# A change to a kernel

A Trainium2 kernel in raw Bass. Each change is traced through the code before it is run; then its result is given, and at the end why.

## The inputs

From the reference program:

~~~python
D_MODEL = 2048
BATCH = 1
SEQ = 256
DEPTH = 1
MIX_WIDTH = D_MODEL
GROUP_WIDTH = MIX_WIDTH // 4
HEAD_DIM = 128
N_HEADS_PER_MIXER = GROUP_WIDTH // HEAD_DIM
CHUNK = 128
SHORT_CONV = 3
CONFORMER_CONV = 31
POOL_WINDOWS = (2, 4, 8, 16)
POOL_GROUP = GROUP_WIDTH // len(POOL_WINDOWS)
D_FF = ((8 * D_MODEL // 3 + 255) // 256) * 256
PLE_DIM = 256
EPS = 1e-6
A_COLS = 2 * GROUP_WIDTH
B_COLS = 3 * GROUP_WIDTH
C_COLS = 2 * GROUP_WIDTH
D_COLS = GROUP_WIDTH
IN_COLS = A_COLS + B_COLS + C_COLS + D_COLS
N_MIXERS = 4
N_SWA = (DEPTH + 3) // N_MIXERS
N_RWKV = (DEPTH + 2) // N_MIXERS
N_MLSTM = (DEPTH + 1) // N_MIXERS
N_FOX = DEPTH // N_MIXERS
SWA_HEAD_DIM = 64
SWA_HEADS = D_MODEL // SWA_HEAD_DIM
SWA_KV_HEADS = SWA_HEADS // 8
SWA_GROUP = SWA_HEADS // SWA_KV_HEADS
SWA_WIDTH = SWA_HEADS * SWA_HEAD_DIM
SWA_KV_WIDTH = SWA_KV_HEADS * SWA_HEAD_DIM
SWA_IN = 2 * SWA_WIDTH + 2 * SWA_KV_WIDTH
SWA_WINDOW = 128
SWA_BLOCK = 128
REL_BUCKETS = 32
RWKV_N_MIX = 6
def setup_inputs(seed=0):
    out = dict(first_inputs(seed))
    for name, value in second_inputs(seed + 1).items():
        if name != "x":
            out[name + "_2"] = value
    return out
def setup_inputs(seed=0):
    import zlib
    import numpy as np
    out = dict(_drawn_inputs(seed))
    spreads = {}
    factors = {'sgu_ln_g': 5.931,
     'sgu_ln_b': 8.0,
     'sgu_b': 4.144,
     'cf_conv_b': 4.358,
     'cf_ln_g': 3.477,
     'cf_ln_b': 8.0,
     'norm_ple_g': 7.846,
     'rel_bias_2': 2.821,
     'swa_norm_2': 4.48,
     'swa_q_gain_2': 8.0,
     'swa_k_gain_2': 8.0,
     'swa_sinks_2': 32.509}
    for name, (base, spread) in spreads.items():
        noise = np.random.default_rng([zlib.crc32(name.encode()), seed]).standard_normal(out[name].shape)
        drawn = base * np.exp(spread * noise) if base else spread * noise
        out[name] = __import__('jax').numpy.asarray(drawn.astype(out[name].dtype))
    for name, factor in factors.items():
        out[name] = (out[name] * factor).astype(out[name].dtype)
    return out
~~~

## The kernel

This version passes the check below. Parts that the changes do not touch are left out, as marked.

~~~python
import numpy as np
from contextlib import ExitStack
import concourse.bass as bass
import concourse.mybir as mybir
F32 = mybir.dt.float32
F32R = mybir.dt.float32r
ALU = mybir.AluOpType
ACT = mybir.ActivationFunctionType
AX = mybir.AxisListType.X
P = 128
D = 2048
S = 256
T = S // P
CW = 512
# ... lines 15 to 49 left out
PROJ_UNIT, OUT_UNIT = 8, 12
WOVEN = [(0, c) for c in range(6)] + [(1, c) for c in range(6)] + [(0, 6), (0, 7), (1, 6), (1, 7)]
DOWN = WOVEN + [(d, c) for d in (2, 3) for c in range(8)]
TAIL = [(0, c) for c in range(4)] + [(1, c) for c in range(4)] + [(0, 4), (0, 5), (1, 4), (1, 5)]
TAIL += [(d, c) for d in (2, 3) for c in range(6)]
class Block:
    def __init__(self, unit, plan, **at):
        self.unit, self.plan, self.at = unit, plan, at
        self.raw, self.quads = START[unit], [p[1] for p in plan if p[0] == "g"]
        self.loads = []
        for p in plan:
            self.loads += {"n": [p], "g": [p, ("u", p[-1])]}.get(p[0], [])
    def split(self, *p):
        return self.v0 + self.plan.index(p)
    def last(self, role):
        return self.v0 + max(i for i, p in enumerate(self.plan) if p[:2] == ("n", role) or p[0] in ("gts", "u")[role])
def plain(role, *chunks):
    return [("n", role, c) for c in chunks]
def quad(kind, q):
    return [(kind, q)]
PAIR_PLAN = plain(0, 4, 3) + quad("g", 0) + plain(1, 4) + quad("g", 1) + quad("g", 2) + quad("u", 0) + quad("t", 0)
PAIR_PLAN += quad("s", 0) + plain(1, 5) + quad("u", 1) + plain(0, 6, 5) + quad("t", 1) + quad("s", 1) + quad("u", 2)
PAIR_PLAN += quad("t", 2) + quad("s", 2) + plain(0, 7) + plain(1, 7, 3, 6)
DOWN_PLANS = [plain(0, 2, 4) + plain(1, 3) + plain(0, 3) + quad("g", 0) + quad("u", 0) + quad("g", 1) + quad("t", 0)
              + quad("s", 0) + plain(1, 2) + quad("u", 1) + plain(0, 5) + quad("t", 1) + quad("s", 1)
              + plain(1, 4) + plain(0, 7, 6) + plain(1, 7, 6, 5),
              plain(0, 3, 2) + quad("g", 0) + quad("u", 0) + plain(0, 4) + quad("t", 0) + quad("g", 1) + plain(0, 5, 7)
# ... lines 77 to 87 stand in the diff
           3: dict(hidden=1, turn=2, m1=12, sums_high=17, mix=19, gate=20, sums_low=21, low=21, silu=21, put=9, fetch=12,
                   **SUMS)}
DOWN_AT = [dict(hidden=1, turn=3, low=13, m1=14, mix=15, mixed_gate=16, bank=18, mixed_up=19, put=9, fetch=11),
           dict(add=1, m1=11, mix=16, mixed_up=17, mixed_gate=19, bank=19)]
TRIPLES, PAIRS_OF_DOWN = 3, 2
SO_PLANS = [plain(0, 2, 3) + plain(1, 2, 3) + quad("g", 0) + quad("u", 0) + plain(0, 4) + quad("t", 0) + plain(0, 5)
            + quad("s", 0) + quad("g", 1) + quad("u", 1) + plain(1, 4) + quad("t", 1) + quad("s", 1)
            + plain(1, 5) + plain(0, 6, 7) + plain(1, 6, 7),
            plain(0, 3, 2) + quad("g", 0) + quad("u", 0) + plain(0, 4) + quad("t", 0) + quad("g", 1) + plain(0, 5, 7)
            + quad("u", 1) + quad("s", 0) + plain(0, 6) + quad("t", 1) + quad("s", 1) + plain(1, 2, 3, 4, 5, 6, 7)]
SO_AT = [dict(scale=2, turn=4, gated=12, high=14, low=14, m1=13, mix=17, mixed_gate=18, mixed_up=19, bank=19, put=10, fetch=10),
         dict(add=1, m1=11, mix=16, mixed_gate=17, mixed_up=18, bank=19)]
PAIR = {0: Block(FFN_UNIT, FIRST_PLAN, **FIRST_AT)}
for _m in range(1, PAIRS):
    PAIR[_m] = Block(PAIR_UNIT[_m], PAIR_PLAN, **(PAIR_AT[1] if _m > 7 and _m % 4 else PAIR_AT[_m % 4]))
DOWNS = [[Block(DOWN_UNIT[_r] + 2 * _e, DOWN_PLANS[_e], **DOWN_AT[_e]) for _e in range(2)] for _r in range(2)]
OUT_PAIRS = [Block(SO_UNIT + 2 * _e, SO_PLANS[_e], **SO_AT[_e]) for _e in range(2)]
BLOCKS = sorted(list(PAIR.values()) + DOWNS[0] + DOWNS[1] + OUT_PAIRS, key=lambda b: b.raw)
def split_order():
    order, s = [], 0
    starts = {b.raw: b for b in BLOCKS}
    while s < CHUNKS:
        if s not in starts:
            order.append(("n", s, s))
            s += 1
            continue
        b = starts[s]
# ... lines 115 to 135 left out
for _block in BLOCKS:
    if "summed" in _block.at:
# ... lines 138 to 141 left out
for _block in BLOCKS:
    for _q, _i in _block.at.get("summed", {}).items():
# ... lines 144 to 179 left out
T_FFN, T_HID, T_PLE, T_SWA, T_K, T_OG = 0, 4, 15, 19, 22, 23
def low_count(n):
    return n + 1 - (n >= T_K)
# ... lines 183 to 203 left out
def build(nc, x, p, norm_mix_g, w_in, sgu_ln_g, sgu_ln_b, sgu_w, sgu_b, sc_conv_w, cf_conv_w,
# ... lines 205 to 217 left out
    with ExitStack() as ctx:
        def sb(name, shape, dt=F32):
            return ctx.enter_context(nc.sbuf_tensor(name, shape, dt))
        def bank(name):
            return ctx.enter_context(nc.psum_tensor(name, [P, 512], F32))
        def sem(name):
            return ctx.enter_context(nc.semaphore(name))
# ... lines 225 to 236 left out
        resid = sb("resid", [P, T, D])
        wide = sb("wide", [P, T, D])
        gates = sb("gates", [P, 4, CW])
        tile = [gates[:].rearrange("p i n -> p (i n)")[:, 1024 * i:1024 * (i + 1)] for i in range(2)]
        tile += [sb(f"tile{i}", [P, 1024]) for i in range(2, 4)]
        with ExitStack() as first:
            y_sums_hi, y_sums_lo = (first.enter_context(nc.sbuf_tensor(n, [P, TRIPLES, 4, P], F32R))
                                    for n in ("y_sums_hi", "y_sums_lo"))
# ... lines 245 to 336 left out
        turned = sem("turned")
# ... lines 338 to 341 left out
        blocks_out = sem("blocks_out")
        turned_hi = sem("turned_hi")
        turned_lo = sem("turned_lo")
        stored = sem("stored")
        y_sums = sem("y_sums")
        y_sums_high = sem("y_sums_high")
# ... lines 348 to 450 left out
        def _(sp_):
            def load(s, view, k, col):
                if s >= RAW:
                    wait_raw_read(sp_, s - RAW)
                sp_.dma_start(w_raw[:, s % RAW], view[:, bass.ds(k, CK), bass.ds(col, CW)]).then_inc(
                    raw_in[s % RAW], 16)
            def move(n, freed=None):
                if freed is not None:
                    sp_.wait_ge(turned, 64 * n)
                    sp_.wait_ge(turned_lo, low_count(freed))
                put(n)
                fetch(n)
            def put(n):
                sp_.wait_ge(blocks_done, n + 1)
                sp_.dma_start(parked[:, :], turn_buffers(n)[0]).then_inc(blocks_out, 16)
            def from_quarters(dst, scratch, landed):
                blocks = scratch.rearrange("(q j) (r m) -> r j q m", q=4, r=4)
                for r in range(4):
                    sp_.dma_start(dst[32 * r:32 * (r + 1)].rearrange("p (q m) -> p q m", q=4), blocks[r]).then_inc(landed, 16)
            def fetch(n):
                sp_.wait_ge(blocks_out, 16 * (n + 1))
                from_quarters(turn_buffers(n)[1], parked, turned)
            def proj(j):
                return wide[:, :, CW * j:CW * (j + 1)], parked_w[j].rearrange("p (t n) -> p t n", t=T)
            def put_proj(j):
                wait_left(sp_, PROJ_UNIT + j)
                sp_.dma_start(proj(j)[1], proj(j)[0]).then_inc(proj_out, 16)
            def fetch_proj(j):
                wait_low(sp_, SPLITS.index(("s",) + BY_DMA[-1]))
                sp_.dma_start(proj(j)[0], proj(j)[1]).then_inc(proj_in, 16)
            def put_mixed(i):
                sp_.wait_ge(mix_blocks, i + 1)
                sp_.dma_start(parked_m[i][:, :], mixed[i % 2]).then_inc(mix_out, 16)
            def fetch_mixed(i):
                sp_.wait_ge(mix_out, 16 * (i + 1))
                from_quarters(mixed[i % 2], parked_m[i], mixed_in)
            def put_probs(n):
                sp_.wait_ge(p_blocks, n + 1)
                sp_.dma_start(parked_p[n % 4][:, :], prob[n % 4][:]).then_inc(p_out[n % 4], 16)
            def fetch_probs(n):
                sp_.wait_ge(p_out[n % 4], 16 * (n // 4 + 1))
                from_quarters(prob[n % 4], parked_p[n % 4], p_in[n % 4])
            for c in range(8):
                cols = slice(S * c, S * (c + 1))
                sp_.dma_start(resid[:, :, cols], x_v[:, :, cols]).then_inc(x_in[c], 16)
                load(c, win_v, CK * c, CW * IN_ORDER[0])
            for dst, src in small_loads:
                sp_.dma_start(dst, src).then_inc(params_in, 16)
            for u in range(1, 8):
                for c in range(8):
                    load(START[u] + c, win_v, CK * c, CW * IN_ORDER[u])
                    if 8 * u + c in (28, 44, 52):
                        put_mixed((28, 44, 52).index(8 * u + c))
                    if 8 * u + c in (30, 46, 54):
                        fetch_mixed((30, 46, 54).index(8 * u + c))
            for j in range(NG):
                load(START[PROJ_UNIT + j], wpp_v, 0, CW * j)
            for j in range(NG):
                for c in range(8):
                    load(START[OUT_UNIT + j] + c, wout_v, OUT_ROWS[c], CW * j)
                    if j >= 2 and c == 4:
                        move(T_FFN + j - 2)
                    if (j, c) in ((1, 3), (1, 7), (2, 7), (3, 3)):
                        put_proj(((1, 3), (1, 7), (2, 7), (3, 3)).index((j, c)))
            def load_block(b, of_role, row, col_of_role, n=None):
                for i, p in enumerate(b.loads):
                    role = int(p[0] == "u" or p[:2] == ("n", 1))
                    load(b.raw + i, of_role[role], row + CK * p[-1], col_of_role[role])
                    if i == b.at.get("put"):
                        put(n)
                    if i == b.at.get("fetch"):
                        fetch(n)
            b = PAIR[0]
# ... lines 524 to 531 stand in the diff
                for e in range(2):
                    load_block(DOWNS[r][e], (wd_v, wd_v), r * KT, (CW * 2 * e, CW * (2 * e + 1)), T_HID + 4 * r + 3)
                for m in range(4 * r + 4, min(4 * r + 8, PAIRS)):
                    load_block(PAIR[m], (wg_v, wu_v), 0, (CW * m, CW * m), T_HID + m - 1)
            for n, (d, c) in enumerate(TAIL):
                load(START[DOWN_UNIT[2]] + n, wd_v, 2 * KT + CK * c, CW * d)
                if n == 12:
                    move(T_HID + PAIRS - 1)
                if n in (3, 6, 9, 16):
                    fetch_proj((3, 6, 9, 16).index(n))
                if n == 22:
                    move(T_PLE)
            for n, (j, c) in enumerate(DOWN):
                load(START[PLE_UNIT] + n, wpg_v, CK * c, CW * j)
                if n == 0:
                    move(T_PLE + 1, freed=T_PLE - 1)
                if n == 6:
                    move(T_PLE + 2, freed=T_PLE)
                if n == 12:
                    move(T_PLE + 3, freed=T_PLE + 1)
                if n == 26:
                    move(T_SWA, freed=T_PLE + 2)
                if n == 28:
                    move(T_SWA + 1, freed=T_PLE + 3)
            for s in range(BY_ACT[0]):
                v, c = divmod(s, 8)
                load(ATT + s, swi_v, CK * c, CW * SWA_ORDER[v])
                if s == 4:
                    move(T_SWA + 2, freed=T_SWA)
            put(T_K)
            fetch(T_K)
# ... lines 563 to 566 left out
            put(T_OG)
            fetch_probs(9)
            fetch(T_OG)
# ... lines 570 to 572 left out
            put(T_OG + 1)
            fetch_probs(11)
            fetch(T_OG + 1)
            for e, b in enumerate(OUT_PAIRS):
                for i, p in enumerate(b.loads):
                    role = int(p[0] == "u" or p[:2] == ("n", 1))
                    load(b.raw + i, swo_v, CK * p[-1], CW * (2 * e + role))
                    if e == 0 and i == 5:
                        put(T_OG + 2)
                    if e == 0 and i == 6:
                        fetch(T_OG + 2)
                    if i == b.at.get("put"):
                        put(T_OG + 3)
                    if i == b.at.get("fetch"):
                        fetch(T_OG + 3)
            for j in range(NG - 1):
                wait_left(sp_, SO_UNIT + j)
                sp_.dma_start(out_v[:, :, CW * j:CW * (j + 1)], resid[:, :, CW * j:CW * (j + 1)]).then_inc(stored, 16)
            for t in range(T):
                sp_.wait_ge(last_sums, t + 1)
                sp_.dma_start(out_v[:, t, 3 * CW:], resid[:, t, 3 * CW:]).then_inc(stored, 16)
            sp_.wait_ge(stored, 16 * (NG - 1 + T))
        @block.gpsimd
        def _(pool):
            pool.memset(ident[:], 0.0).then_inc(consts, 1)
            pool.memset(minus_half[:], -0.5).then_inc(consts, 1)
            pool.wait_ge(consts, 2)
            pool.affine_select(out=ident[:], in_=ident[:], compare_op=ALU.not_equal, fill=1.0, base=0,
                               pattern=[[-1, P]], channel_multiplier=1).then_inc(consts, 1)
            pool.wait_ge(consts, 3)
            pool.memset(tile[4][32:33, 896:928], 1.0).then_inc(consts, 1)
            pool.wait_ge(consts, 4)
            pool.wait_ge(x_in[3], 16)
            for dst, src in other_loads:
                pool.dma_start(dst, src).then_inc(late_in, 16)
            pool.wait_ge(late_in, 16 * len(other_loads))
            causal = tile[6][:, 0:512].rearrange("p (h n) -> p h n", h=4)
            pool.affine_select(out=causal, in_=causal, compare_op=ALU.is_ge, fill=0.0, base=0,
                               pattern=[[0, 4], [-1, P]], channel_multiplier=1).then_inc(masked, 1)
            def rsqrt(k, src, n, scale):
                pool.wait_ge(want, k + 1)
                pool.tensor_scalar(eps_ms[:, k, 0:n], src, scale, EPS, ALU.mult, ALU.add).then_inc(eps_done, 1)
                pool.wait_ge(eps_done, k + 1)
                pool.tensor_tensor(rs[:, k, 0:n], eps_ms[:, k, 0:n], minus_half[:, 0:n], ALU.pow).then_inc(got, 1)
            rsqrt(R_X, ms[:, R_X, 0:T], T, 1.0 / D)
            pool.wait_ge(bias_sb, 1)
            pool.dma_start(bias_rows, tile[4][0:32, 512:896]).then_inc(bias_out, 16)
# ... lines 620 to 626 stand in the diff
                               accum_op=ALU.add).then_inc(tops_added[i % 2], 16)
            rsqrt(R_PLE, ms[:, R_PLE, 0:T], T, 1.0 / D)
            pool.dma_start(big[:, :], final_norm_g.rearrange("(l n) -> l n", l=1).partition_broadcast(P)).then_inc(bias_in, 16)
            rsqrt(R_FIN, ms[:, R_FIN, 0:T], T, 1.0 / D)
            rsqrt(R_SWA, ssq_x1[:], T, 1.0 / D)
            def load_bias(g):
                src = bass.AP(bias_rows.tensor, g * HG * 3 * P, [[1, P], [3 * P, HG], [1, 2 * P]])
                pool.dma_start(bias_of(g), src).then_inc(bias_tile[g % 3], 16)
            def weights_low(i):
                s = POOL_LOW[i]
                v = OWN[s]
                pool.wait_ge(hi_ready, v + 1)
                pool.tensor_tensor(w_lo[:, v % SPL], w_raw[:, s % RAW], w_hi[:, v % SPL].bitcast(F32),
                                   ALU.subtract).then_inc(low_by_pool, 1)
            pool.wait_ge(x1_ready, 1)
            pool.wait_ge(bias_out, 16)
            load_bias(0)
            wait_left(pool, PLE_UNIT + 3)
            load_bias(1)
            load_bias(2)
            rsqrt(R_K, ms[:, R_K, 0:8], 8, 1.0 / HD)
            for g in range(4):
                wait_left(pool, SWA_UNIT + 1 + g)
                pool.tensor_tensor(tile[5][:], tile[1][:], tile[1][:], ALU.mult).then_inc(q_squares, 1)
                if g:
                    weights_low(3 * g - 2)
                rsqrt(R_Q + g, ms[:, R_Q + g, :], 16, 1.0 / HD)
# ... lines 654 to 662 left out
        def _(act):
# ... lines 664 to 670 left out
            def split_high(v):
# ... lines 672 to 681 left out
                if kind == "u":
                    act.activation(w_hi[:, v % SPL, 1], w_raw[:, s % RAW, 1], ACT.Copy).then_inc(hi_ready, 1)
                else:
                    src = sums_of(v) if kind in "ts" else w_raw[:, s % RAW]
                    act.activation(w_hi[:, v % SPL], src, ACT.Copy).then_inc(hi_ready, 1)
            def copy_tops(b, q):
# ... lines 688 to 695 left out
                act.activation(weight_sums(g, u)[:, 1:3], w_raw[:, g % RAW:g % RAW + 2, 0],
                               ACT.Copy).then_inc(tops_copied, 1)
# ... lines 698 to 703 left out
            def high(h, dst, gains=None, halves=2):
                for i in range(halves):
                    wait_half(act, h + i)
                    if gains is None:
                        last = act.activation(dst[:, 2 * i:2 * i + 2], half_tile(h + i), ACT.Copy)
                    else:
                        for k in range(2):
                            last = act.activation(dst[:, 2 * i + k], half_tile(h + i)[:, k], ACT.Copy,
                                                  scale=gains[:, 2 * i + k:2 * i + k + 1])
                    last.then_inc(feat_hi, 1)
            def turned_high(n, dst, gains=None):
                act.wait_ge(turned, 64 * (n + 1))
                src, dst = turned_tile(n), quarters(dst)
                if gains is None:
                    last = act.activation(dst, src, ACT.Copy)
                else:
                    for k in range(4):
                        last = act.activation(dst[:, k], src[:, k], ACT.Copy, scale=gains[:, k:k + 1])
                last.then_inc(turned_hi, 1)
            def ffn_turned_high(j):
                turned_high(T_FFN + j, yh[:, 4 * j:4 * j + 4], vec[:, V_FFN + 4 * j:V_FFN + 4 * j + 4])
# ... lines 725 to 728 left out
            def keys():
                act.wait_ge(turned, 64 * (T_K + 1))
                for t in range(T):
                    last = act.activation(quarters(feat(3))[:, :, t], turned_tile(T_K)[:, :, t], ACT.Copy)
                last.then_inc(turned_hi, 1)
            def copy(h, dst, scale=1.0):
                for i in range(2):
                    wait_half(act, h + i)
                    act.activation(dst[:, 512 * i:512 * (i + 1)], tp[(h + i) % 2][:], ACT.Copy,
                                   scale=scale).then_inc(tp_left["a"], 1)
            def copy_mixed(i, dst):
                act.wait_ge(mixed_in, 64 * (i + 1))
                for t in range(T):
                    last = act.activation(quarters(dst)[:, :, t], mixed_tile(i)[:, :, t], ACT.Copy)
                last.then_inc(mix_copied, 1)
            def conv_product(lag):
# ... lines 745 to 749 left out
                for f in range(4):
                    src, w_, _ = conv_operands(lag, f)
                    last = act.activation(lag_tile[n % 2][:, f, lag:S], src, ACT.Copy, scale=w_)
                last.then_inc(lag_product, 1)
            def square(row, j, junk=6):
                if row or j:
                    act.wait_ge(squares, 8 * row + 2 * j)
                for t in range(T):
                    act.activation(tok(junk)[:, t], resid[:, t, CW * j:CW * (j + 1)], ACT.Square,
# ... lines 759 to 762 left out
            act.activation(rden[:, 11, :], minus_half[:, 0:8], ACT.Copy)
            for u in range(8):
                for c in range(8):
                    s = START[u] + c
                    if s == 0:
                        act.wait_ge(raw_in[0], 16)
                        act.activation(w_hi[:, 0, 0], w_raw[:, 0, 0], ACT.Copy).then_inc(w0_half, 1)
                        act.activation(w_hi[:, 0, 1], w_raw[:, 0, 1], ACT.Copy).then_inc(hi_ready, 1)
# ... lines 771 to 779 left out
                    if (u, c) == (1, 5):
                        wait_half(act, H_INIT + 1)
                        act.activation(hh[:, 12:14], half_tile(H_INIT + 1), ACT.Copy).then_inc(feat_hi, 1)
                        act.wait_ge(bias_psum, 1)
                        act.activation(tile[4][0:32, 512:896], sp[0][0:32, 0:384], ACT.Copy).then_inc(bias_sb, 1)
# ... lines 785 to 788 left out
                    if (u, c) == (3, 3):
                        wait_left(act, U_A)
                        take(U_H, tok(2), ACT.Copy, rx)
# ... lines 792 to 794 left out
                    if (u, c) == (5, 3):
                        wait_left(act, U_CG)
                        take(U_BG, tok(2), ACT.Copy, rx)
                    if (u, c) == (6, 2):
                        act.wait_ge(gated_conv, 1)
                        act.activation(hh[:, 0:4], feat(5), ACT.Copy).then_inc(mix_hi, 1)
                    if (u, c) == (6, 3):
                        act.wait_ge(mix_blocks, M_SC + 1)
                        take(U_D, tok(3), ACT.Copy, rx)
# ... lines 804 to 812 left out
                split(START[PROJ_UNIT + j])
            act.wait_ge(conv, 4 * TAPS)
            take(U_U, tok(3), ACT.Gelu_apprx_tanh, rx)
            take(PROJ_UNIT, wide_v[:, :, 0:CW], ACT.Copy, 1.0)
            for j in range(NG):
                for c in range(8):
                    split(START[OUT_UNIT + j] + c)
                    if j == 0 and c < 3:
                        take(PROJ_UNIT + 1 + c, wide_v[:, :, CW * (c + 1):CW * (c + 2)], ACT.Copy, 1.0)
                    if (j, c) == (0, 1):
                        wait_half_left(act, H_PO + 1)
                        for i in range(2):
                            wait_half(act, H_CN + i)
                            for k in range(2):
                                f = 2 * i + k
                                last = act.activation(feat(6)[:, f], half_tile(H_CN + i)[:, k], ACT.Silu,
                                                      bias=vec[:, V_LB + f:V_LB + f + 1],
                                                      scale=vec[:, V_LG + f:V_LG + f + 1])
                            last.then_inc(tp_left["a"], 1)
                        wait_half_left(act, H_CN + 1)
                        act.activation(hh[:, 12:16], feat(6), ACT.Copy).then_inc(mix_hi, 1)
                    if (j, c) == (0, 3):
                        high(H_OA, hh[:, 8:12])
                    if j and c == 4:
                        wait_left(act, OUT_UNIT + j - 1)
                        if j == 1:
                            act.wait_ge(mix_ready, 2)
# ... lines 840 to 847 stand in the diff
            def copy_m1(b):
                act.wait_ge(used, b.split("g", b.quads[-1]) + 1)
                if b.no == 1:
                    act.wait_ge(y_sums_low, 1)
                act.activation(gates[:, 0], tp[0][:], ACT.Copy).then_inc(m1_copied, 1)
            def gate(m):
                act.wait_ge(gate_sum, m + 1)
                for t in range(T):
                    last = act.activation(tok(0)[:, t], tok(0)[:, t], ACT.Silu, scale=rf[:, t:t + 1])
                last.then_inc(silu_done, 1)
            def h_sums_to_high(r):
                act.wait_ge(h_sums, 4 * r + 4)
                act.activation(h_sums_hi[:], h_wide[:], ACT.Copy).then_inc(h_sums_high, 1)
            def pair(m):
                b = PAIR[m]
                for i in range(len(b.plan)):
# ... lines 864 to 872 stand in the diff
                        wait_left(act, OUT_UNIT + 3)
                        square(1, 3, junk=7)
                    if i == b.at.get("low3"):
                        ffn_turned_high(3)
                    if i == b.at.get("sums_high"):
                        h_sums_to_high(m // 4)
                    if i == b.at.get("low"):
                        hidden_high(m - 1)
                    if i == b.at["m1"]:
                        copy_m1(b)
                    if i == b.at["silu"]:
                        if m == 0:
                            act.wait_ge(got, R_FFN + 1)
                        gate(m)
            def down(r, e):
                b = DOWNS[r][e]
                for i in range(len(b.plan)):
                    split_high(b.v0 + i)
                    if i == b.at.get("low"):
                        hidden_high(4 * r + 3)
                    if i == b.at["m1"]:
                        copy_m1(b)
            for m in range(4):
                pair(m)
            for r in range(2):
                for e in range(2):
                    down(r, e)
# ... lines 900 to 943 left out
            def keep_output(g, r):
# ... lines 945 to 949 left out
                act.activation(dst.rearrange("p k (q n) -> p k q n", q=4), src, ACT.Copy).then_inc(tp_left["a"], 1)
            def og_high(g):
                act.wait_ge(og_ready, g + 1)
                q = slice(4 * g, 4 * g + 4)
                act.activation(oh[:, q], out_t[:, q], ACT.Copy).then_inc(turned_hi, 1)
            for v in range(9):
                for c in range(8):
# ... lines 957 to 969 left out
                    if (v, c) in ((0, 7), (1, 0)):
                        t = v
                        act.wait_ge(x1_ready, 5)
                        act.activation(wide[:, t], resid[:, t], ACT.Square,
                                       accum_out=ssq_x1[:, t:t + 1]).then_inc(squares, 1)
                    if (v, c) == (1, 3):
                        act.wait_ge(prod, 2)
                        take(SWA_UNIT, tok(0), ACT.Copy, rr)
# ... lines 978 to 983 left out
                    if c == 3 and 2 <= v <= 5:
                        if v > 2:
                            act.wait_ge(q_squares, v - 2)
                        take(SWA_UNIT + v - 1, tok(1), ACT.Copy, rr)
# ... lines 988 to 1005 left out
            for e, b in enumerate(OUT_PAIRS):
                for i in range(len(b.plan)):
# ... lines 1008 to 1015 left out
                    if i == b.at["m1"]:
                        copy_m1(b)
        @block.vector
        def _(dve):
# ... lines 1020 to 1079 left out
            def turned_low(n, dst, hi, gains=None):
# ... lines 1081 to 1089 left out
                last.then_inc(turned_lo, 1)
            def ffn_turned_low(j):
                q = slice(4 * j, 4 * j + 4)
                turned_low(T_FFN + j, yl[:, q], yh[:, q], vec[:, V_FFN + 4 * j:V_FFN + 4 * j + 4])
# ... lines 1094 to 1099 left out
            def add_resid(u, j):
                wait_unit(dve, u)
                for t in range(T):
                    cols = resid[:, t, CW * j:CW * (j + 1)]
                    last = dve.tensor_tensor(cols, acc[u % 2][t], cols, ALU.add)
                last.then_inc(left["d"], 1)
            def request(k, count):
# ... lines 1107 to 1132 left out
            for u in range(8):
                for c in range(8):
# ... lines 1135 to 1148 left out
                    if (u, c) == (1, 0):
                        request(R_X, 8)
# ... lines 1151 to 1270 left out
            def sum_y(i):
                y_ = gates[:, 0:TRIPLES].rearrange("p q (k t n) -> p q k t n", k=2, t=T)
                a11, a12, a21, a22 = y_[:, :, 0, 0], y_[:, :, 1, 0], y_[:, :, 0, 1], y_[:, :, 1, 1]
                if i:
                    dve.wait_ge(y_sums, i)
                if i == 0:
                    dve.wait_ge(turned_lo, T_FFN + 2)
                    k = slice(0, CK * TRIPLES)
                    dve.tensor_tensor(gates[:, 0:TRIPLES].rearrange("p q (k n) -> p (q k) n", k=2), yh[:, k].bitcast(F32),
                                      yl[:, k].bitcast(F32), ALU.add).then_inc(y_sums, 1)
                if i == 1:
                    dve.tensor_tensor(a22, a21, a22, ALU.subtract).then_inc(y_sums, 1)
                if i == 2:
                    dve.tensor_tensor(a21, a11, a21, ALU.subtract).then_inc(y_sums, 1)
                if i == 3:
                    dve.tensor_tensor(a11, a22, a11, ALU.subtract).then_inc(y_sums, 1)
                if i == 4:
                    dve.tensor_tensor(a12, a12, a11, ALU.add).then_inc(y_sums, 1)
            for j in range(NG):
                for c in range(8):
                    split(START[OUT_UNIT + j] + c)
                    if (j, c) == (0, 0):
                        wait_left(dve, U_U)
                        dve.wait_ge(sgu_sum, 1)
                        for t in range(T):
                            for h in range(4):
                                cols = slice(P * h, P * (h + 1))
                                last = dve.scalar_tensor_tensor(tok(5)[:, t, cols], sp[t][:, cols],
                                                                vec[:, V_SB + h:V_SB + h + 1], tok(3)[:, t, cols],
                                                                ALU.add, ALU.mult)
                        last.then_inc(oa_ready, 1)
                    if (j, c) == (0, 2):
                        dve.wait_ge(mix_hi, 2)
                        dve.tensor_tensor(hl[:, 12:16], feat(6), hh[:, 12:16].bitcast(F32), ALU.subtract).then_inc(mix_ready, 1)
                    if (j, c) == (0, 3):
                        low(H_OA, hl[:, 8:12], hh[:, 8:12])
                    if j and c == 3:
                        add_resid(OUT_UNIT + j - 1, j - 1)
                    if j and c == 4:
                        wait_left(dve, OUT_UNIT + j - 1)
# ... lines 1311 to 1318 stand in the diff
                b, up = PAIR[m], tok(1)
                wait_unit(dve, b.unit + 1)
                dve.wait_ge(mixed_up, 3 * b.no)
                dve.tensor_tensor(gates[:, 2:4], acc_pair[(b.unit + 1) % 2][:], gates[:, 2:4], ALU.add).then_inc(left["d"], 1)
                wait_left(dve, b.unit + 1)
                dve.wait_ge(silu_done, m + 1)
                for t in range(T):
                    last = dve.scalar_tensor_tensor(up[:, t], up[:, t], rf[:, t:t + 1], tok(0)[:, t], ALU.mult, ALU.mult)
                last.then_inc(up_sum, 1)
            def turn_hidden(m):
                dve.wait_ge(up_sum, m + 1)
                turn(T_HID + m, tok(1))
            def hidden_low(m):
                q = slice(4 * (m % 4), 4 * (m % 4) + 4)
                turned_low(T_HID + m, hl[:, q], hh[:, q])
            def mix(b):
                m5, m6, m7 = tp[1][:], sp[0][:], sp[1][:]
                dve.wait_ge(used, b.v0 + max(b.plan.index(p) for p in b.plan if p[0] == "s") + 1)
                dve.wait_ge(m1_copied, b.no)
                dve.tensor_tensor(gates[:, 2], m6, gates[:, 0], ALU.add).then_inc(mixed_up, 1)
                dve.wait_ge(mixed_up, 3 * b.no - 2)
                dve.tensor_tensor(gates[:, 1], m7, gates[:, 2], ALU.add).then_inc(mixed_up, 1)
                dve.wait_ge(mixed_up, 3 * b.no - 1)
                dve.tensor_tensor(gates[:, 2:4], m5.unsqueeze(1).to_broadcast([P, 2, CW]), gates[:, 1:3][:, ::-1],
                                  ALU.subtract).then_inc(mixed_up, 1)
            def sum_gate(b):
                wait_unit(dve, b.unit)
                dve.wait_ge(mixed_up, 3 * b.no)
                dve.tensor_tensor(gates[:, 0:2], acc_pair[b.unit % 2][:], gates[:, 0:2], ALU.add).then_inc(left["d"], 1)
                wait_left(dve, b.unit)
                dve.engine_nop().then_inc(gate_sum, 1)
            def columns(d):
                return resid[:, :, CW * d:CW * (d + 1)]
            def add_mixed_gate(b, d):
# ... lines 1353 to 1355 left out
                dve.tensor_tensor(columns(d), gates[:, 0:2], columns(d), ALU.add).then_inc(mixed_added, 1)
            def add_mixed_up(b, d):
                dve.wait_ge(mixed_up, 3 * b.no)
                dve.tensor_tensor(columns(d), gates[:, 2:4], columns(d), ALU.add).then_inc(mixed_added, 1)
            def add_bank(b, d, after):
                wait_unit(dve, b.unit + d % 2)
                dve.wait_ge(mixed_added, after)
                dve.tensor_tensor(columns(d), acc_pair[(b.unit + d) % 2][:], columns(d), ALU.add).then_inc(left["d"], 1)
            def sum_h(r):
                if r < 2:
                    a_ = turn_buffers(T_HID + 4 * r)[1].rearrange("p (q c k t n) -> p c k t q n", q=4, c=2, k=2, t=T)
                    into = h_wide[:].rearrange("p c (k t) (q n) -> p c k t q n", k=2, q=4)
                else:
                    a_ = out_t[:, 0:4].rearrange("p (c k) (t n) -> p c k t n", c=2, t=T)
                    into = h_wide[:].rearrange("p c (k t) n -> p c k t n", k=2)
                    dve.wait_ge(og_ready, 1)
                a11, a12, a21, a22 = a_[:, :, 0, 0], a_[:, :, 1, 0], a_[:, :, 0, 1], a_[:, :, 1, 1]
                s2, s4, s3, s1 = into[:, :, 0, 0], into[:, :, 1, 0], into[:, :, 0, 1], into[:, :, 1, 1]
                dve.tensor_tensor(s1, a21, a22, ALU.subtract).then_inc(h_sums, 1)
                dve.tensor_tensor(s3, a11, a21, ALU.subtract).then_inc(h_sums, 1)
                dve.wait_ge(h_sums, 4 * r + 1)
                dve.tensor_tensor(s2, s1, a11, ALU.subtract).then_inc(h_sums, 1)
                dve.wait_ge(h_sums, 4 * r + 3)
                dve.tensor_tensor(s4, a12, s2, ALU.add).then_inc(h_sums, 1)
            def h_sums_to_low(r):
                dve.wait_ge(h_sums_high, r + 1)
                dve.tensor_tensor(h_sums_lo[:], h_wide[:], h_sums_hi[:].bitcast(F32), ALU.subtract).then_inc(h_sums_low, 1)
            def pair(m):
# ... lines 1384 to 1390 stand in the diff
                    if i == b.at.get("low2"):
                        ffn_turned_low(2)
                    if i == b.at.get("resid"):
                        add_resid(OUT_UNIT + 3, 3)
                    if i == b.at.get("turned"):
                        wait_left(dve, OUT_UNIT + 3)
                        turn(T_FFN + 3, resid[:, :, 3 * CW:])
                    if i == b.at.get("request"):
                        request(R_FFN, 16)
                    if i == b.at.get("low3"):
                        ffn_turned_low(3)
                    if i == b.at.get("hidden"):
                        hidden(m - 1)
                    if i == b.at.get("add"):
                        add_bank(DOWNS[m // 4 - 1][1], 3, 4 * (m // 4 - 1) + 4)
                    if i == b.at.get("sums"):
                        sum_h(m // 4)
                    if i == b.at.get("turn"):
                        turn_hidden(m - 1)
                    if i == b.at.get("sums_low"):
                        h_sums_to_low(m // 4)
                    if i == b.at["mix"]:
                        mix(b)
                    if i == b.at["gate"]:
                        sum_gate(b)
                    if i == b.at.get("low"):
                        hidden_low(m - 1)
            def down(r, e):
                b, n = DOWNS[r][e], 2 * (2 * r + e)
                gate_first = b.at["mixed_gate"] <= b.at["mixed_up"]
                for i in range(len(b.plan)):
# ... lines 1422 to 1430 left out
                    if i == b.at["mix"]:
                        mix(b)
# ... lines 1433 to 1445 left out
            for n in range(len(TAIL)):
# ... lines 1447 to 1456 left out
                if n in (14, 16, 22):
                    d = (14, 16, 22).index(n)
                    wait_left(dve, DOWN_UNIT[2] + d)
                    turn(T_PLE + d, resid[:, :, CW * d:CW * (d + 1)])
                if n in (19, 22):
                    ple_turned_low((19, 22).index(n))
            def add_gated(j):
# ... lines 1464 to 1467 left out
                cols = resid[:, :, CW * j:CW * (j + 1)]
                dve.tensor_tensor(cols, cols, tok(0), ALU.add).then_inc(x1_ready, 1)
            for n in range(len(DOWN)):
# ... lines 1471 to 1474 left out
                if n == 4:
                    wait_left(dve, PLE_UNIT - 1)
                    turn(T_PLE + 3, resid[:, :, 3 * CW:])
                if n == 5:
                    request(R_PLE, 24)
# ... lines 1480 to 1483 left out
                if n in (18, 20, 28):
                    j = (18, 20, 28).index(n)
                    dve.wait_ge(x1_ready, j + 1)
                    turn(T_SWA + j, resid[:, :, CW * j:CW * (j + 1)])
# ... lines 1488 to 1539 left out
            def gated(g):
                wait_half_left(dve, H_PV[g, 2])
                dve.wait_ge(turned, 64 * (T_OG + g + 1))
# ... lines 1543 to 1547 left out
            def og_low(g):
                dve.wait_ge(turned_hi, T_OG + g + 1)
                q = slice(4 * g, 4 * g + 4)
                dve.tensor_tensor(ol[:, q], out_t[:, q], oh[:, q].bitcast(F32), ALU.subtract).then_inc(turned_lo, 1)
            for v in range(9):
                for c in range(8):
# ... lines 1554 to 1558 left out
                    if (v, c) == (0, 5):
                        low(H_SWA, hl[:, 12:16], hh[:, 12:16], gfs[:, 12:16])
                        request(R_FIN, 32)
                    if (v, c) == (0, 6):
                        dve.wait_ge(got, R_FIN + 1)
                        dve.wait_ge(bias_in, 16)
                        for t in range(T):
                            last = dve.scalar_tensor_tensor(resid[:, t], resid[:, t], rs[:, R_FIN, t:t + 1], big[:],
# ... lines 1567 to 1622 left out
            for e, b in enumerate(OUT_PAIRS):
                n = 8 + 2 * e
                for i in range(len(b.plan)):
# ... lines 1626 to 1638 left out
                    if i == b.at["mix"]:
                        mix(b)
# ... lines 1641 to 1647 left out
            for t in range(T):
                dve.wait_ge(last_bank, t + 1)
                cols = resid[:, t, 3 * CW:]
                dve.tensor_tensor(cols, acc[(SO_UNIT + 3) % 2][t], cols, ALU.add).then_inc(last_sums, 1)
        @block.tensor
        def _(pe):
# ... lines 1654 to 1698 left out
            def turn_x(c):
                pe.wait_ge(x_in[c], 16)
                free(H_X + c)
                for k in range(2):
                    for t in range(T):
                        f = CK * c + k
                        last = pe.transpose(half_tile(H_X + c)[:, k, P * t:P * (t + 1)],
                                            resid[:, t, P * f:P * (f + 1)], ident[:])
# ... lines 1707 to 1801 left out
            def block(b, xh, xl, sums_hi, sums_lo, before, by_bank=None):
                gate_, up = acc[b.unit % 2], acc[(b.unit + 1) % 2]
                m1, m5, m6, m7 = tp[0][:], tp[1][:], sp[0][:], sp[1][:]
                products = {"n0": [gate_[0], gate_[1]] * CK, "n1": [up[0], up[1]] * CK,
                            "g": [m1, gate_[0]], "u": [up[0]], "t": [m7, m6], "s": [m5, gate_[1]]}
# ... lines 1807 to 1825 left out
                for i, p in enumerate(b.plan):
# ... lines 1827 to 1841 left out
                    if kind == "g":
                        product(m1, tokens(q, 0, 0), v, 0)
# ... lines 1844 to 1855 left out
            def pair(m):
                def before(i, p):
                    if m == 0:
                        if i == 0:
                            pe.wait_ge(turned_lo, T_FFN + 2)
                        if p == ("n", 0, 4):
                            pe.wait_ge(turned_lo, T_FFN + 3)
                        if p == ("n", 0, 6):
                            pe.wait_ge(turned_lo, T_FFN + 4)
                        if p == ("u", 0):
                            pe.wait_ge(y_sums_low, 1)
                block(PAIR[m], yh, yl, y_sums_hi, y_sums_lo, before)
            def down(r, e):
                b = DOWNS[r][e]
                late = min(i for i, p in enumerate(b.plan) if p[0] == "n" and p[-1] >= 6)
                def before(i, p):
                    if e == 0 and i == 0:
                        pe.wait_ge(turned_lo, T_HID + 4 * r + 3)
                    if e == 0 and i == late:
                        pe.wait_ge(turned_lo, T_HID + 4 * r + 4)
# ... lines 1876 to 1885 left out
            for n, (d, c) in enumerate(TAIL):
                if n == 0:
                    pe.wait_ge(turned_lo, T_HID + PAIRS - 1)
                if n == 8:
                    pe.wait_ge(turned_lo, T_HID + PAIRS)
                chunk(START[DOWN_UNIT[2]] + n, DOWN_UNIT[2] + d, c, hh, hl)
            for n, (j, c) in enumerate(DOWN):
                if j == 0 and c in (0, 2, 4, 6):
                    pe.wait_ge(turned_lo, T_PLE + c // 2 + 1)
# ... lines 1895 to 1925 left out
            for v in range(9):
                for c in range(8):
                    u = SWA_UNIT + v
                    if v == 0 and c in (0, 2, 4):
                        pe.wait_ge(turned_lo, T_SWA + c // 2 + 1)
# ... lines 1931 to 1933 left out
                    if (v, c) == (0, 2):
                        pe.wait_ge(x1_ready, 4)
                        to_features(H_SWA, resid[:, :, 3 * CW:])
# ... lines 1937 to 1951 left out
            def before_out(i, p):
                if i == 0:
                    pe.wait_ge(turned_lo, low_count(T_OG + 1))
                if p == ("n", 0, 4):
                    pe.wait_ge(turned_lo, low_count(T_OG + 2))
                if p == ("n", 0, 6):
                    pe.wait_ge(turned_lo, low_count(T_OG + 3))
# ... lines 1959 to 1987 left out
~~~

## The check

Each version is built for the chip and then run in the instruction-level simulator with its race detector on. The run must end, and the outputs must be finite and agree with the reference within bounds. A version can fail by a data race, a semaphore race, a deadlock, NaN or inf, wrong values, a read of memory that it has not written, or a refusal by the build. The simulator fills memory that was never written with NaN and refuses most reads of bytes that still belong to an earlier tile.

## Change 1, to the kernel above

~~~diff
--- before.py
+++ after.py
@@ -77,11 +77,11 @@
               + quad("u", 1) + quad("s", 0) + plain(1, 5) + quad("t", 1) + quad("s", 1)
               + plain(1, 7, 4, 2) + plain(0, 6) + plain(1, 6, 3)]
 SUMS = dict(copied={1: [0], 5: [1], 10: [2]}, summed={0: 5, 1: 11, 2: 14})
-FIRST_PLAN = plain(0, 3) + plain(1, 3) + quad("g", 0) + quad("g", 1) + plain(0, 4) + quad("g", 2) + quad("u", 0)
-FIRST_PLAN += quad("t", 0) + quad("s", 0) + plain(1, 4) + quad("u", 1) + plain(0, 5) + quad("t", 1) + quad("s", 1)
-FIRST_PLAN += quad("u", 2) + plain(0, 6) + quad("t", 2) + quad("s", 2) + plain(0, 7) + plain(1, 5, 6, 7)
-FIRST_AT = dict(low2=2, resid=3, turned=4, request=5, low3=12, m1=12, mix=20, gate=20, silu=21,
-                copied={1: [0], 5: [1], 9: [2]}, summed={0: 5, 1: 11, 2: 14})
+FIRST_PLAN = plain(0, 2) + plain(1, 2) + plain(0, 3) + plain(1, 3) + quad("g", 0) + quad("g", 1) + quad("u", 0)
+FIRST_PLAN += plain(0, 4) + quad("t", 0) + quad("s", 0) + plain(1, 4) + quad("u", 1) + plain(0, 5) + quad("t", 1)
+FIRST_PLAN += quad("s", 1) + plain(1, 5) + plain(0, 6, 7) + plain(1, 6, 7)
+FIRST_AT = dict(resid=1, turned=2, low2=3, request=3, low3=11, m1=13, mix=18, gate=19, silu=19,
+                copied={2: [0], 5: [1]}, summed={0: 6, 1: 11})
 PAIR_AT = {0: dict(add=1, m1=12, mix=19, gate=20, silu=21, **SUMS),
            1: dict(hidden=1, turn=2, m1=12, mix=19, gate=20, low=21, silu=21, put=9, fetch=12, **SUMS),
            2: dict(hidden=1, sums=4, turn=5, m1=12, mix=19, gate=20, low=21, silu=21, put=10, fetch=13, **SUMS),
@@ -524,8 +524,12 @@
             for i, p in enumerate(b.loads):
                 role = int(p[0] == "u" or p[:2] == ("n", 1))
                 load(b.raw + i, (wg_v, wu_v)[role], CK * p[-1], 0)
-                if i in (4, 9):
-                    move(T_FFN + 2 + i // 8)
+                if i == 4:
+                    move(T_FFN + 2)
+                if i == 9:
+                    put(T_FFN + 3)
+                    sp_.wait_ge(turned_lo, low_count(T_FFN + 2))
+                    fetch(T_FFN + 3)
             for m in range(1, 4):
                 load_block(PAIR[m], (wg_v, wu_v), 0, (CW * m, CW * m), T_HID + m - 1)
             for r in range(2):
@@ -620,7 +624,7 @@
             rsqrt(R_SGU, mv[:, :, 1], 8, 1.0)
             rsqrt(R_CONF, cmv[:, :, 1], T, 1.0)
             for i, (a, b) in enumerate(BY_DMA):
-                if i == 3:
+                if i == 2:
                     rsqrt(R_FFN, ms[:, R_FFN, 0:T], T, 1.0 / D)
                 pool.wait_ge(tops_copied, i + 1)
                 pool.dma_start(wide[:, i % 2, CW:3 * CW], w_raw[:, b % RAW].rearrange("p k n -> p (k n)"),
@@ -840,8 +844,11 @@
                         square(1, j - 1, junk=7)
                     if j >= 2 and c == 1:
                         ffn_turned_high(j - 2)
+                    if (j, c) == (3, 7):
+                        act.wait_ge(y_sums, 5)
+                        act.activation(y_sums_hi[:], gates[:, 0:TRIPLES].rearrange("p q (f n) -> p q f n", f=4),
+                                       ACT.Copy).then_inc(y_sums_high, 1)
             rf = rs[:, R_FFN]
-            y_wide = gates[:, 0:TRIPLES].rearrange("p q (f n) -> p q f n", f=4)
             def hidden_high(m):
                 q = 4 * (m % 4)
                 turned_high(T_HID + m, hh[:, q:q + 4])
@@ -864,9 +871,6 @@
                     for q in b.at.get("copied", {}).get(i, ()):
                         copy_tops(b, q)
                     split_high(b.v0 + i)
-                    if m == 0 and i == 0:
-                        act.wait_ge(y_sums, 5)
-                        act.activation(y_sums_hi[:], y_wide, ACT.Copy).then_inc(y_sums_high, 1)
                     if i == b.at.get("low2"):
                         ffn_turned_high(2)
                     if i == b.at.get("turned"):
@@ -1311,8 +1315,8 @@
                         turn(T_FFN + j - 1, resid[:, :, CW * (j - 1):CW * j])
                     if j >= 2 and c == 1:
                         ffn_turned_low(j - 2)
-                    if j == 3 and c in (2, 5, 6, 7):
-                        for i in {2: (0,), 5: (1,), 6: (2,), 7: (3, 4)}[c]:
+                    if j == 3 and c in (2, 3, 5, 6):
+                        for i in {2: (0,), 3: (1,), 5: (2, 3), 6: (4,)}[c]:
                             sum_y(i)
             rf = rs[:, R_FFN]
             def hidden(m):
@@ -1384,7 +1388,7 @@
                 b = PAIR[m]
                 for i in range(len(b.plan)):
                     split_low(b.v0 + i)
-                    if m == 0 and i == 1:
+                    if m == 0 and i == 0:
                         dve.wait_ge(y_sums_high, 1)
                         dve.tensor_tensor(y_sums_lo[:], gates[:, 0:TRIPLES].rearrange("p q (f n) -> p q f n", f=4),
                                           y_sums_hi[:].bitcast(F32), ALU.subtract).then_inc(y_sums_low, 1)
~~~

### Trace

1. The hunks, in order.
- Hunk 1: `FIRST_PLAN` drops triple 2. It now has quads 0 and 1 and plain chunks 2 to 7 for both roles. `FIRST_AT` moves resid to 1, turned to 2, low2 and request to 3, low3 to 11, m1 to 13, mix to 18, gate and silu to 19, with two copies and two sums.
- Hunk 2: SP's `move(T_FFN + 3)` at load 9 becomes put, then a wait on `turned_lo`, then fetch. It touches DRAM `parked` and the turn buffers.
- Hunk 3: Pool's `rsqrt(R_FFN)` goes from i 3 to i 2.
- Hunks 4 and 5: ACT's `y_sums_hi` copy moves from PAIR[0] index 0 to (j,c)=(3,7).
- Hunk 6: DVE's `sum_y` steps move to c = 2, 3, 5, 6.
- Hunk 7: DVE's `y_sums_lo` moves from index 1 to index 0.

2. Plan by hand. Indices: 0 n02, 1 n12, 2 n03, 3 n13, 4 g0, 5 g1, 6 u0, 7 n04, 8 t0, 9 s0, 10 n14, 11 u1, 12 n05, 13 t1, 14 s1, 15 n15, 16 n06, 17 n07, 18 n16, 19 n17. That is 20 entries. Loads: n02, n12, n03, n13, g0, u0, g1, u1, n04, n14, n05, n15, n06, n07, n16, n17, so 16 as before. Every chunk 0 to 7 is covered for both roles, so the sum of products is complete.

3. Do any events fall off the plan? The last index is 19, and gate and silu are at 19, so each fires. `mix` at 18 waits for the product at index 14, which is earlier. `copy_m1` at 13 waits for g1 at index 5. All fire.

4. Feature readiness. n02 reads yh[4:6], which belongs to FFN turn 1. PE waits `turned_lo` T_FFN+2 = 2 at i == 0, which covers features 0 to 7, chunks 0 to 3. n04 waits 3 and n06 waits 4. The first u0 waits `y_sums_low`; g0 precedes it and takes m1 from unsummed `tokens(q, 0, 0)` in the printed line. The remaining lines of that loop are left out.

5. The y sums. Step 0 is at c=2, step 1 at c=3, steps 2 and 3 at c=5, step 4 at c=6; each after step 0 has `dve.wait_ge(y_sums, i)`. ACT waits `y_sums` 5 at (3,7), after DVE's c=6 work. DVE's low at index 0 waits `y_sums_high` 1, which ACT gives before PAIR[0]. No cycle is visible. ACT's later overwrite of gates[:,0] in `copy_m1` waits `y_sums_low` only where `b.no == 1`, which is kept.

6. Pool. PAIR[0] now yields two DMA additions rather than three, so i == 2 is the first of PAIR[1], the same relative position as before. `request(R_FFN, 16)` is at DVE index 3, and ACT's `square(1, 3)` is at index 2. `gate(0)` waits `got` at index 19. Pool reaches the rsqrt after tops copied at ACT indices 2 and 5. This chain runs forward.

7. Order of low2 and turned. Before: low2 at 2, turned at 4. DVE's `ffn_turned_low(2)` therefore preceded `turn(T_FFN + 3)`. Now turned is at 2 and low2 at 3, so the turn comes first. What rested on the old order? `blocks_done` 4, on which `put(3)` waits, used to imply that low 2 had been reached on DVE, hence `turned_hi` 3, hence ACT's `act.wait_ge(turned, 64 * (n + 1))` = 192. That meant all four DMAs of `fetch(2)` had landed.

8. Follow SP through the new order. After load 4, `move(T_FFN + 2)`: waits `blocks_done` 3, writes `parked`, waits `blocks_out` 48, then issues four DMAs that read `parked` into `turn_buffers(2)[1]`, each adding 16 to `turned`, from 128 up to 192. SP does not wait for them. It issues loads 5 to 9, then `put(3)`: `sp_.wait_ge(blocks_done, n + 1)` = 4, then `sp_.dma_start(parked[:, :], turn_buffers(n)[0])`. `parked` carries no index, so this write hits the bytes that fetch(2) reads.

9. Does the added wait order them? `sp_.wait_ge(turned_lo, low_count(T_FFN + 2))` = 3 stands after `put(T_FFN + 3)` and before `fetch(3)`. It protects the fetch destination, which low 2 still reads, and the `turned` count. It does not stand before the write of `parked`.

10. Do the loads between order them? Load 9 waits for the raw slot's reader at distance RAW. RAW's value is left out, but `w_raw[:, g % RAW:g % RAW + 2]` must not wrap for quads at offsets 2, 5 and 7 of successive 16-load blocks, and an 8-slot ring fits this. Load 9 then waits only for the split of load 1, plan index 1. ACT's wait for `turned` 192 comes at index 3, after `split_high` of index 3. Only a read at index 4 or later would carry it, which would need a ring of five or fewer.

11. Does `blocks_done` 4 carry it another way? DVE gives it from `turn(T_FFN + 3)` at index 2, after `add_resid(OUT_UNIT + 3, 3)` and `wait_left`. DVE's splits 0 to 2 depend on ACT's splits 0 to 2, before ACT's turned wait. `y_sums_high` came at (3,7), also before it. None waits for fetch(2)'s `turned`. The body of `turn` is left out; a `blocks_out` wait there would cover put(2), not the fetch.

12. Is there a sign that this order is needed? In `move`, the freed path has `sp_.wait_ge(turned, 64 * n)` before `put(n)`, used for T_PLE+1, where the turn also precedes the earlier low. For n=3 that would be 192. The new code has no such wait. The Trainium skill's page "DMA: Bandwidth & Descriptors" states that two DMAs on one queue or engine are not ordered and only the completion semaphore orders them, so sharing SP's queue closes nothing.

13. Would it hang instead? ACT index 3 needs fetch(2), issued after load 4. DVE index 3 then gives `turned_lo` 3. SP after put(3) passes and issues fetch(3). ACT and DVE at index 11 take it. Load 9 is already issued, which index 10 needs; load 10 is needed only at index 12. PE's n04 at index 7 needs `turned_lo` 3, given at index 3. No cycle.

14. Weighing. Products, sums and counts hold. The open place is DRAM `parked`: the four reads of fetch(2) and the write of put(3) have no printed wait for `turned` 192 between them, because the reversal of turned and low2 removed the chain that carried it. The detector should report this before any value is compared. The doubt that remains is a wait in the unseen body of `turn`. The forecast is a data race.

Verdict before the run: it fails with a data race (chance of passing: 20 in 100).

### Result

The version passed the check. It also gave the right result on a Trainium2 chip.

## Why change 1 passed

A near version failed with a data race:

~~~text
RaceCondition: Single-core race (core 0)
WRITE(tile3) without proper synchronization with prior op READ(tile3) which is Activation instruction #252, but this WRITE is only synchronized with Activation instructions through #248. The current op is SDMA packets on HWDGE queue of SP (qSPDynamicHW) engines 0,1,2,3,4,5,6,7,8,9,10,11,12,13,14,15 (#168 on engine 0).
Prior Instruction I-2077 : ACT Activation wait:S[turned]>=192 out=[dt.float32r@yh_set+2048:[[4096, 128], [1, 256]]] in=[dt.float32@tile3_set:[[1024, 128], [32, 2], [256, 4], [1, 32]], 0, dt.float32@vec_set+24:[[114, 128], [1, 1]], 0] func=ActivationFunctionType.Copy 
[cut]
~~~

From that version to this one:

~~~diff
--- before.py
+++ after.py
@@ -525,6 +525,10 @@
                 role = int(p[0] == "u" or p[:2] == ("n", 1))
                 load(b.raw + i, (wg_v, wu_v)[role], CK * p[-1], 0)
-                if i in (4, 9):
-                    move(T_FFN + 2 + i // 8)
+                if i == 4:
+                    move(T_FFN + 2)
+                if i == 9:
+                    put(T_FFN + 3)
+                    sp_.wait_ge(turned_lo, low_count(T_FFN + 2))
+                    fetch(T_FFN + 3)
             for m in range(1, 4):
                 load_block(PAIR[m], (wg_v, wu_v), 0, (CW * m, CW * m), T_HID + m - 1)
~~~

The easiest place to break is the destination of `fetch(T_FFN + 3)`. Change 1 puts `turned=2` before `low2=3`, so `blocks_done` 4 no longer implies that turn 2's data has been consumed.

The near version, with `move(T_FFN + 2 + i // 8)` at load 9, shows the result. An SP DMA writes `tile3` while ACT #252, waiting `turned` >= 192, may still read it into yh+2048. At 256 per feature that is feature 8, the first copy of `ffn_turned_high(2)`. The DMA was ordered only through ACT #248. The DMA is likely the fetch, since `put` writes `parked`.

The added `sp_.wait_ge(turned_lo, low_count(T_FFN + 2))` waits for 3. The low part subtracts the high part and signals `turned_lo`, so both readers are finished. It cannot deadlock: low 2 needs `fetch(2)`, issued after load 4, and the splits through index 3.

The deciding rule comes from the message: a DMA overwriting a buffer must be ordered after its last engine read. The skill page on DMA also makes semaphores the means of ordering.

`put(T_FFN + 3)` over `parked` stands before this wait. The run reported no race there; a queue-order allowance in the checker or an earlier wait is likely, but neither is shown. The simulator pass and one correct chip result do not prove that order on the chip.

The trace in hindsight. The forecast was wrong. Step 9 read the added wait correctly: it protects "the fetch destination, which low 2 still reads". Step 11 is right that none of those splits follows ACT's `turned` wait. Step 14 turned the lack of such a wait before the write of `parked` into an expected report: "The detector should report this before any value is compared."

That assumed, unchecked, that the detector treats a DMA's reads and a later DMA's write on the same SP queue as unordered. Step 12 cited only part of the page. It also says that when a later descriptor on one engine's queue completes, the earlier one has finished reading. That favours this read-then-write pair on each engine, though nothing orders the 16 engines against each other.

The printed code showed a deliberate split: `put` before the wait, `fetch` after it, placing the guard exactly at the exposed `tile3` write. Step 10's finding that load 9 does not carry ACT's index-3 work agrees with the near message.

To carry over. When a reordering lets a block be turned before the previous one is consumed, check that the fetch waits for the last reader of its destination. Keep that separate from the scratch write-after-read between two DMAs of one queue, where a missing wait is a concern for packets on different engines.
